# A change to a kernel

A Trainium2 kernel in Tile for eight cores. Each change is traced through the code before it is run; then its result is given, and at the end why.

## The reference

~~~python
import jax, jax.numpy as jnp
from jax import lax
import numpy as np
D_MODEL = 1024
BATCH = 1
SEQ = 1024
DEPTH = 1
D_MIX = D_MODEL
ATTN_HEADS = 8
HEAD_DIM = 64
D_ATTN = ATTN_HEADS * HEAD_DIM
D_CONV = D_MIX - D_ATTN
CONV_GROUPS = 8
CONV_K = 31
DILATED_PATTERNS = ((128, 1), (512, 4), (2048, 16))
BLK = 128
D_FF = 2816
D_IN = 3 * D_ATTN + 2 * D_CONV
EPS = 1e-6
kernel_name = "hybrid_dilated_attn_conformer_conv_macaron"
def _rms(x, g):
    xf = x.astype(jnp.float32)
    y = xf * lax.rsqrt(jnp.mean(xf * xf, axis=-1, keepdims=True) + EPS)
    return (y * g.astype(jnp.float32)).astype(x.dtype)
def _layernorm(x, g, b):
    xf = x.astype(jnp.float32)
    mu = jnp.mean(xf, axis=-1, keepdims=True)
    var = jnp.mean(jnp.square(xf - mu), axis=-1, keepdims=True)
    y = (xf - mu) * lax.rsqrt(var + EPS)
    return (y * g.astype(jnp.float32) + b.astype(jnp.float32)).astype(x.dtype)
def _swiglu(x, w_gate, w_up, w_down):
    return (jax.nn.silu(x @ w_gate) * (x @ w_up)) @ w_down
def _banded_causal_attn(q, k, v, steps):
    Bp, L, H, Dh = q.shape
    N = L // BLK
    qb = q.reshape(Bp, N, BLK, H, Dh)
    kb = k.reshape(Bp, N, BLK, H, Dh)
    vb = v.reshape(Bp, N, BLK, H, Dh)
    def with_prev(a):
        prev = jnp.concatenate([jnp.zeros_like(a[:, :1]), a[:, :-1]], axis=1)
        return jnp.concatenate([prev, a], axis=2)
    kk, vv = with_prev(kb), with_prev(vb)
    s = jnp.einsum('bnqhd,bnkhd->bnhqk', qb, kk,
                   preferred_element_type=jnp.float32) * (Dh ** -0.5)
    qi = jnp.arange(BLK)[:, None]
    ci = jnp.arange(2 * BLK)[None, :]
    dist = BLK + qi - ci
    band = (dist >= 0) & (dist <= steps)
    first = (jnp.arange(N) == 0)[:, None, None] & (ci < BLK)[None]
    mask = band[None] & jnp.logical_not(first)
    s = jnp.where(mask[None, :, None], s, jnp.float32(-1e30))
    m = jnp.max(s, axis=-1, keepdims=True)
    p = jnp.exp(s - m)
    l = jnp.sum(p, axis=-1, keepdims=True)
    o = jnp.einsum('bnhqk,bnkhd->bnqhd', (p / l).astype(v.dtype), vv,
                   preferred_element_type=jnp.float32)
    lse = (m + jnp.log(l))[..., 0]
    return o.reshape(Bp, L, H, Dh), lse.transpose(0, 1, 3, 2).reshape(Bp, L, H)
def _dilated_causal_attn(q, k, v, window, dilation):
    B, S, H, Dh = q.shape
    span = dilation * BLK
    S_pad = -(-S // span) * span
    L = S_pad // dilation
    def strided(a):
        a = jnp.pad(a, ((0, 0), (0, S_pad - S), (0, 0), (0, 0)))
        return a.reshape(B, L, dilation, H, Dh).transpose(0, 2, 1, 3, 4).reshape(B * dilation, L, H, Dh)
    o, lse = _banded_causal_attn(strided(q), strided(k), strided(v), window // dilation)
    o = o.reshape(B, dilation, L, H, Dh).transpose(0, 2, 1, 3, 4).reshape(B, S_pad, H, Dh)[:, :S]
    lse = lse.reshape(B, dilation, L, H).transpose(0, 2, 1, 3).reshape(B, S_pad, H)[:, :S]
    return o, lse
def _conformer_conv(a, gate, conv_w, conv_b, ln_g, ln_b):
    glu = a * jax.nn.sigmoid(gate)
    y = lax.conv_general_dilated(
        glu, conv_w[:, None, :], window_strides=(1,), padding=[(CONV_K - 1, 0)],
        dimension_numbers=('NWC', 'WIO', 'NWC'), feature_group_count=D_CONV)
    y = y + conv_b
    return jax.nn.silu(_layernorm(y, ln_g, ln_b))
def setup_float32(seed: int = 0) -> dict:
    key = jax.random.key(0)
    ks = jax.random.split(key, 20)
    L = DEPTH
    def nrm(k, shape, scale):
        return jax.random.normal(k, shape, jnp.float32) * scale
    def gain(k, shape):
        return 1.0 + 0.02 * jax.random.normal(k, shape, jnp.float32)
    return {
        "x": jax.random.normal(ks[0], (BATCH, SEQ, D_MODEL), jnp.float32),
        "ffn1_norm": gain(ks[1], (L, D_MODEL)),
        "ffn1_w_gate": nrm(ks[2], (L, D_MODEL, D_FF), D_MODEL ** -0.5),
        "ffn1_w_up": nrm(ks[3], (L, D_MODEL, D_FF), D_MODEL ** -0.5),
        "ffn1_w_down": nrm(ks[4], (L, D_FF, D_MODEL), D_FF ** -0.5),
        "mix_norm": gain(ks[5], (L, D_MODEL)),
        "w_in": nrm(ks[6], (L, D_MODEL, D_IN), D_MODEL ** -0.5),
        "q_norm": gain(ks[7], (L, HEAD_DIM)),
        "k_norm": gain(ks[8], (L, HEAD_DIM)),
        "conv_w": nrm(ks[9], (L, CONV_K, D_CONV), CONV_K ** -0.5),
        "conv_b": nrm(ks[10], (L, D_CONV), 0.02),
        "conv_ln_g": gain(ks[11], (L, D_CONV)),
        "conv_ln_b": nrm(ks[12], (L, D_CONV), 0.02),
        "w_out": nrm(ks[13], (L, D_MIX, D_MODEL), D_MIX ** -0.5),
        "ffn2_norm": gain(ks[14], (L, D_MODEL)),
        "ffn2_w_gate": nrm(ks[15], (L, D_MODEL, D_FF), D_MODEL ** -0.5),
        "ffn2_w_up": nrm(ks[16], (L, D_MODEL, D_FF), D_MODEL ** -0.5),
        "ffn2_w_down": nrm(ks[17], (L, D_FF, D_MODEL), D_FF ** -0.5),
    }
def reference_float32(x, ffn1_norm, ffn1_w_gate, ffn1_w_up, ffn1_w_down, mix_norm, w_in, q_norm, k_norm,
              conv_w, conv_b, conv_ln_g, conv_ln_b, w_out, ffn2_norm, ffn2_w_gate, ffn2_w_up,
              ffn2_w_down):
    B, S, _ = x.shape
    h = x
    for l in range(DEPTH):
        h = h + 0.5 * _swiglu(_rms(h, ffn1_norm[l]), ffn1_w_gate[l], ffn1_w_up[l], ffn1_w_down[l])
        u = _rms(h, mix_norm[l]) @ w_in[l]
        q, k, v, ca, cg = jnp.split(
            u, np.cumsum([D_ATTN, D_ATTN, D_ATTN, D_CONV]).tolist(), axis=-1)
        q = _rms(q.reshape(B, S, ATTN_HEADS, HEAD_DIM), q_norm[l])
        k = _rms(k.reshape(B, S, ATTN_HEADS, HEAD_DIM), k_norm[l])
        v = v.reshape(B, S, ATTN_HEADS, HEAD_DIM)
        outs, lses = [], []
        for window, dilation in DILATED_PATTERNS:
            o, lse = _dilated_causal_attn(q, k, v, window, dilation)
            outs.append(o)
            lses.append(lse)
        wts = jax.nn.softmax(jnp.stack(lses, axis=0), axis=0)
        attn = jnp.sum(wts[..., None] * jnp.stack(outs, axis=0), axis=0)
        attn = attn.reshape(B, S, D_ATTN).astype(h.dtype)
        conv = _conformer_conv(ca, cg, conv_w[l], conv_b[l], conv_ln_g[l], conv_ln_b[l])
        h = h + jnp.concatenate([attn, conv], axis=-1) @ w_out[l]
        h = h + 0.5 * _swiglu(_rms(h, ffn2_norm[l]), ffn2_w_gate[l], ffn2_w_up[l], ffn2_w_down[l])
    return h
_drawn_inputs = setup_float32
def setup_float32(seed=0):
    import zlib
    import numpy as np
    out = dict(_drawn_inputs(seed))
    spreads = {}
    factors = {'ffn1_norm': 6.081,
     'mix_norm': 5.854,
     'q_norm': 8.0,
     'k_norm': 8.0,
     'conv_b': 29.312,
     'conv_ln_g': 47.432,
     'conv_ln_b': 56.912,
     'ffn2_norm': 7.826}
    for name, (base, spread) in spreads.items():
        noise = np.random.default_rng([zlib.crc32(name.encode()), seed]).standard_normal(out[name].shape)
        drawn = base * np.exp(spread * noise) if base else spread * noise
        out[name] = __import__('jax').numpy.asarray(drawn.astype(out[name].dtype))
    for name, factor in factors.items():
        out[name] = (out[name] * factor).astype(out[name].dtype)
    return out
def setup_inputs():
    return {k: jnp.asarray(v).astype(jnp.bfloat16) for k, v in setup_float32(0).items()}
def reference(**inputs):
    out = reference_float32(**{k: v.astype(jnp.float32) for k, v in inputs.items()})
    return jax.tree.map(lambda v: v.astype(jnp.bfloat16), out)
~~~

## The kernel

This version passes the check below. Parts that the changes do not touch are left out, as marked.

~~~python
import contextlib
import numpy as np
import ml_dtypes
import concourse.bass as bass
from concourse import mybir
from concourse.replica_groups import get_cc_xor_peer_info, get_hbm_peer
B16 = mybir.dt.bfloat16
F32 = mybir.dt.float32
I32 = mybir.dt.int32
ALU = mybir.AluOpType
ACT = mybir.ActivationFunctionType
AX = mybir.AxisListType
EPS = 1e-6
D = 1024
FF = 2816
FH = FF // 2
GROUPS = [list(range(8))]
PAIRS = ("core_a", "core_b")
ALL = ("core_a", "core_b", "hbm")
def input_shard_spec():
    return {
        "x": (None, PAIRS, None),
        "ffn1_w_gate": (None, None, "hbm"),
        "ffn1_w_up": (None, None, "hbm"),
        "ffn1_w_down": (None, "hbm", None),
        "ffn2_w_gate": (None, None, "hbm"),
        "ffn2_w_up": (None, None, "hbm"),
        "ffn2_w_down": (None, "hbm", None),
    }
def _mask_table():
    t = np.arange(1024)
    off = 7 - t // 128
    inner = t % 128
    p = np.arange(128)[:, None]
    d = 128 * off + p - inner
    c = ((d >= 0) & (d <= 128)).astype(np.int64)
    c += (d >= 0) & (d <= 512) & (d % 4 == 0)
    c += (d >= 0) & (d <= 2048) & (d % 16 == 0)
    return np.array([1e30, 0.0, -np.log(2.0), -np.log(3.0)])[c].astype(np.float32)
def kernel(tc, ins, outs):
# ... lines 41 to 45 left out
    ET = mybir.EngineType
    with contextlib.ExitStack() as st:
        cpool = st.enter_context(tc.sbuf_pool(name="consts", bufs=1))
        wpool = st.enter_context(tc.sbuf_pool(name="weights", bufs=18))
        apool = st.enter_context(tc.sbuf_pool(name="acts", bufs=1))
# ... lines 51 to 53 left out
        def mm_tile(nm):
            return psum.tile([128, 1024], F32, tag="mm", name=nm)
        def h_tile(nm):
            return psum.tile([128, 512], F32, tag="mm", name=nm)
        def f_tile(nm):
            return pst.tile([128, 512], F32, tag="tp", name=nm)
        def tp_tile(nm):
            return pst.tile([128, 1024], B16, tag="tp", name=nm)
        ident = cpool.tile([128, 128], B16, name="ident")
        vec1 = cpool.tile([8, 128], B16, name="vec1")
        nc.gpsimd.dma_start(out=vec1[:], in_=ins["ffn1_norm"][0, :].rearrange("(k p) -> k p", p=128))
        nc.gpsimd.memset(ident[:], 0.0)
        nc.gpsimd.affine_select(
            out=ident[:],
            in_=ident[:],
            compare_op=ALU.not_equal,
            fill=1.0,
            base=0,
            pattern=[[-1, 128]],
            channel_multiplier=1,
        )
        xin = ins["x"]
        xs = [apool.tile([128, D], B16, tag=f"s{i + 1}", name=f"x{i}") for i in range(2)]
        def load_x(engine, i, h):
            cs = slice(512 * h, 512 * h + 512)
            engine.dma_start(out=xs[i][:, cs], in_=xin[0, i * 128 : i * 128 + 128, cs])
        load_x(nc.sync, 0, 0)
        load_x(nc.scalar, 1, 0)
        load_x(nc.scalar, 0, 1)
        x_own = apool.tile([128, D], B16, tag="xo", name="x_own")
        par_pe = nc.tensor.snap(nc.tensor.partition_id() % 2)
        mhalf = cpool.tile([128, 2], F32, name="mhalf")
        nc.gpsimd.memset(mhalf[:], -0.5)
        vecs = cpool.tile([18, 128], B16, name="vecs")
        nc.gpsimd.memset(vecs[:], 0.0)
        for i, nm in ((0, "mix_norm"), (8, "ffn2_norm")):
            nc.gpsimd.dma_start(out=vecs[i : i + 8, :], in_=ins[nm][0, :].rearrange("(k p) -> k p", p=128))
        nc.gpsimd.dma_start(out=vecs[16:17, 0:64], in_=ins["q_norm"][:, :])
        nc.gpsimd.dma_start(out=vecs[17:18, 0:64], in_=ins["k_norm"][:, :])
        loads = {}
        def gate(label, inst):
            tc.add_manual_dep(
                loads[label].ins,
                inst.ins.name,
                mybir.DependencyInfo(mybir.DependencyClass.Sync, mybir.DependencyReason.DATA),
                reason="an exchange goes before this load",
            )
        def load_cols(name, c0, c1, ks, pieces=1, between=None):
            w, n = c1 - c0, ks.stop - ks.start
            t = wpool.tile([128, 2048], B16, tag="w", name="w")
            v = t[:, 0 : n * w].rearrange("p (k f) -> p k f", k=n)
            src = ins[name][0, :, :].rearrange("(k p) f -> p k f", p=128)
            for k in range(0, n, n // pieces):
                k1 = k + n // pieces
                if between and k:
                    between()
                load = nc.sync.dma_start(out=v[:, k:k1, :], in_=src[:, ks.start + k : ks.start + k1, c0:c1])
            loads[name, c0, ks.start] = load
            return v
        def load_rows(name, j0, j1):
            n = j1 - j0
            t = wpool.tile([128, 2048], B16, tag="w", name="w")
            v = t[:, 0 : n * D].rearrange("p (j f) -> p j f", j=n)
            src = ins[name][0, :, :].rearrange("(j p) f -> p j f", p=128)
            loads[name, j0] = nc.sync.dma_start(out=v, in_=src[:, j0:j1, :])
            return v
        ALLK, LO, HI = slice(0, 8), slice(0, 4), slice(4, 8)
        with tc.manual_schedule(engines={ET.SP}):
            f1_g, f1_u = [], []
            for a in range(0, FH, 256):
                b = min(a + 256, FH)
                if a == 0:
                    f1_g.append(load_cols("ffn1_w_gate", a, b, ALLK, 2, lambda: load_x(nc.sync, 1, 1)))
                    f1_u.append(load_cols("ffn1_w_up", a, b, ALLK, 2))
                else:
                    f1_g.append(load_cols("ffn1_w_gate", a, b, ALLK))
                    f1_u.append(load_cols("ffn1_w_up", a, b, ALLK))
            f1_d = [load_rows("ffn1_w_down", a, min(a + 2, 11)) for a in range(0, 11, 2)]
            pid = nc.sync.partition_id()
            par = nc.sync.snap(pid % 2)
            nc.sync.dma_start(out=x_own[:], in_=xin[0, bass.ds(par * 128, 128), :])
            win = {}
            for i, ks in ((0, LO), (1, LO), (0, HI), (1, HI), (3, LO), (3, HI), (4, LO), (4, HI), (2, LO), (2, HI)):
                win[i, ks.start] = load_cols("w_in", 512 * i, 512 * (i + 1), ks)
            mask = cpool.tile([128, 1024], F32, name="mask")
            loads["mask"] = nc.sync.dma_start(out=mask[:], in_=mask_d[:, :])
            convb = cpool.tile([1, 512], B16, name="convb")
            loads["convb"] = nc.sync.dma_start(out=convb[:], in_=ins["conv_b"][:, :])
            lng = cpool.tile([128, 512], B16, name="lng")
            nc.sync.dma_start(out=lng[:], in_=ins["conv_ln_g"][0, :].partition_broadcast(128))
            lnb = cpool.tile([128, 512], B16, name="lnb")
            nc.sync.dma_start(out=lnb[:], in_=ins["conv_ln_b"][0, :].partition_broadcast(128))
            wout = {j: load_rows("w_out", j, j + 2) for j in (4, 6, 0, 2)}
            f2_c = [(0, 512), (512, 1024), (1024, FH)]
            f2_w = {}
            for a, b in f2_c:
                for ks in (LO, HI):
                    for nm in ("gate", "up"):
                        f2_w[nm, a, ks.start] = load_cols("ffn2_w_" + nm, a, b, ks)
            f2_d = [load_rows("ffn2_w_down", a, min(a + 2, 11)) for a in range(0, 11, 2)]
        recv1 = apool.tile([128, D], B16, name="recv1")
        send1 = apool.tile([128, D], B16, tag="s1", name="send1")
        qk_send = apool.tile([128, 8, 128], B16, name="qk_send")
        qk_recv = apool.tile([128, 8, 128], B16, name="qk_recv")
        v_send = apool.tile([128, 8, 66], B16, name="v_send")
        v_recv = apool.tile([128, 8, 66], B16, name="v_recv")
        glu = apool.tile([128, 512], B16, name="glu")
        glu_prev = apool.tile([32, 512], B16, name="glu_prev")
        nc.gpsimd.memset(glu_prev[:], 0.0)
        o_send = apool.tile([128, 8, 64], B16, name="o_send")
        o_recv = apool.tile([128, 8, 64], B16, name="o_recv")
        h2x = apool.tile([128, D], B16, name="h2x")
        send2 = [apool.tile([128, 512], B16, name=f"send2_{i}") for i in range(2)]
        recv2 = [apool.tile([128, 512], B16, name=f"recv2_{i}") for i in range(2)]
        g_cols = [(256 * g, 256 * g + 256) for g in range(4)]
        NG = len(g_cols)
        gat = [apool.tile([128, 8, b - a], B16, name=f"gat{i}") for i, (a, b) in enumerate(g_cols)]
        G = apool.tile([128, 8, 160], B16, name="G")
        A2A = "R P S F -> S P R F"
        ones16 = cpool.tile([1, 128], B16, name="ones16")
        nc.vector.memset(ones16[:], 1.0)
        filler = cpool.tile([128, 512], B16, name="filler")
        nc.vector.memset(filler[:], 1.0)
        def keep_busy(n, tile=f_tile):
            ps = tile("ps_idle")
            for _ in range(n):
                nc.tensor.matmul(ps[:], filler[:, 0:128], filler[:], start=True, stop=True)
        gain1 = cpool.tile([128, 8], F32, name="gain1")
        gains = cpool.tile([128, 18], F32, name="gains")
        gqk = cpool.tile([64, 1], F32, name="gqk")
        cdiag = cpool.tile([128, 8, 16, 64], B16, name="cdiag")
        dummy = cpool.tile([128, 1], F32, name="dummy")
        def preload(func):
            nc.scalar.activation(dummy[:], mhalf[:, 0:1], func, scale=0.0)
        def evac_dve(dst, tp, g, ks):
            n = ks.stop - ks.start
            nc.vector.tensor_tensor(
                dst[:, ks, :],
                tp[:, ks.start * 128 : ks.stop * 128].rearrange("p (k t) -> p k t", t=128),
                g[:, ks].unsqueeze(2).broadcast_to([128, n, 128]),
                ALU.mult,
            )
        def evac_act(dst, tp, g, ks):
            for k in range(ks.start, ks.stop):
                nc.scalar.activation(dst[:, k, :], tp[:, k * 128 : (k + 1) * 128], ACT.Copy, scale=g[:, k : k + 1])
        def transposes(tp, src, ks):
            for k in range(ks.start, ks.stop):
                cs = slice(k * 128, (k + 1) * 128)
                nc.tensor.transpose(tp[:, cs], src[:, cs], ident[:])
        shared = [recv1, qk_recv, v_recv, glu_prev, o_recv, h2x] + recv2 + gat
        with tc.collective(
            replica_groups=GROUPS,
            shared_outs=[t[:] for t in shared],
            sems=9 + NG,
        ) as cc, tc.manual_schedule(engines={ET.PE, ET.DVE, ET.Activation}):
            s_pair, s_qk, s_v, s_glu, s_o, s_h2 = cc.sems[:6]
# ... lines 210 to 212 left out
            def to_peer(dst, src, sem):
                for arm in tc.SwitchCoreId([ET.Pool], n=128):
                    peer = get_hbm_peer(arm.pa)
                    cc.remote_dma(
                        dst,
                        src,
                        remote_sem=sem,
                        pid=peer.peer_pid,
                        routing_id=peer.peer_routing_id,
                        dma_engine_mask=peer.peer_dma_mask,
                    )
                cc.wait_inc(sem, 16, acquire=[dst])
# ... lines 225 to 240 left out
            def to_first(t, sem, last):
                for arm in tc.SwitchCoreId([ET.Pool], n=128):
                    r = arm.logical % 8
                    if r:
# ... lines 245 to 254 left out
                        if last:
                            cc.wait_inc(
                                s_sent,
                                NG * first.peer_dma_mask.bit_count(),
                                acquire_for_writing=[g[:, 0, :] for g in gat],
                                block_collective=True,
                            )
                    else:
                        masks = [get_cc_xor_peer_info(arm.logical + i, i).peer_dma_mask for i in range(1, 8)]
                        cc.wait_inc(sem, sum(m.bit_count() for m in masks), acquire=[t[:, 1:8, :]])
            keep_busy(4, h_tile)
            preload(ACT.Silu)
            xT = apool.tile([128, 8, 256], B16, tag="a4", name="xT")
            ssx = tpool.tile([128, 2], F32, tag="ss2", name="ssx")
            vx = tpool.tile([128, 2], F32, tag="vx", name="vx")
            rx = tpool.tile([128, 2], F32, tag="rx", name="rx")
            def x_half(h):
                ks = (LO, HI)[h]
                for i in range(2):
                    tp = tp_tile("tp_x")
                    transposes(tp, xs[i][:, ks.start * 128 : ks.stop * 128], LO)
                    if (h, i) == (0, 0):
                        tpv = tp_tile("tp_vec1")
                        nc.tensor.transpose(tpv[:, 0:8], vec1[:], ident[0:8, 0:8])
                        nc.vector.tensor_copy(gain1[:], tpv[:, 0:8])
                    evac = evac_act if (ks, i) == (HI, 0) else evac_dve
                    evac(xT[:, ks, 128 * i : 128 * i + 128], tp, gain1[:, ks], LO)
            x_half(0)
            keep_busy(1, h_tile)
            def x_squares():
                for i in range(2):
                    junk = tpool.tile([128, D], B16, tag="t2", bufs=4, name="junk")
                    nc.scalar.activation(junk[:], xs[i][:], ACT.Square, accum_out=ssx[:, i : i + 1])
                nc.gpsimd.tensor_scalar(vx[:], ssx[:], 1.0 / D, EPS, ALU.mult, ALU.add)
                nc.gpsimd.tensor_tensor(rx[:], vx[:], mhalf[:], ALU.pow)
            eye2 = cpool.tile([128, 64], B16, name="eye2")
            nc.gpsimd.dma_start(out=eye2[:], in_=eye2_d[:, :])
            cw_raw = cpool.tile([31, 512], B16, name="cw_raw")
            nc.gpsimd.dma_start(out=cw_raw[:], in_=ins["conv_w"][0, :, :])
            nc.gpsimd.memset(v_send[:], 1.0)
            nc.gpsimd.memset(G[64:128, :, 157:160], 0.0)
            diag = tpool.tile([128, 2, 256], B16, tag="dr", bufs=1, name="diag")
            R = apool.tile([128, 256], F32, name="R")
            def diagonal(dst, r, i):
                ts = slice(128 * i, 128 * i + 128)
                nc.vector.tensor_scalar(dst[:, 0, ts], ident[:], r[:, i : i + 1], None, ALU.mult)
                nc.vector.scalar_tensor_tensor(
                    dst[:, 1, ts], ident[:], r[:, i : i + 1], dst[:, 0, ts], ALU.mult, ALU.subtract
                )
            def spread(ps, d):
                for n in range(2):
                    nc.tensor.matmul(ps[:, 0:256], filler[:, 0:128], d[:, n, :], start=n == 0, stop=n == 1)
            def row_scales():
                for i in range(2):
                    diagonal(diag, rx, i)
                ps = h_tile("ps_r")
                spread(ps, diag)
                nc.vector.tensor_copy(R[:], ps[:, 0:256])
            def tables():
                tpv = psum.tile([128, 256], B16, tag="mm", name="tp_vecs")
                nc.tensor.transpose(tpv[:, 0:18], vecs[:], ident[0:18, 0:18])
                nc.vector.tensor_copy(gains[:], tpv[:, 0:18])
                nc.vector.tensor_scalar(gqk[:], gains[0:64, 16:17], gains[0:64, 17:18], -0.125, ALU.mult, ALU.mult)
            cwp = cpool.tile([128, 8, 16], B16, name="cwp")
            def conv_tables():
                nc.vector.memset(cwp[:], 0.0)
                tpw = psum.tile([128, 256], B16, tag="mm", name="tp_cw")
                for m in range(4):
                    nc.tensor.transpose(
                        tpw[:, 32 * m : 32 * m + 31], cw_raw[:, 128 * m : 128 * m + 128], ident[0:31, 0:31]
                    )
                taps = tpw[:, 0:128].rearrange("p (m i two) -> p m i two", m=4, two=2)
                pairs = cwp[:].rearrange("p (m g) i -> p m g i", g=2)
                for g in range(2):
                    ch = slice(64 * g, 64 * g + 64)
                    nc.vector.tensor_copy(pairs[0:64, :, g, :], taps[ch, :, :, 0])
                    nc.vector.tensor_copy(pairs[64:128, :, g, 0:15], taps[ch, :, 0:15, 1])
                for g in range(8):
                    nc.gpsimd.tensor_tensor(
                        cdiag[:, g, :, :],
                        eye2[:].unsqueeze(1).broadcast_to([128, 16, 64]),
# ... lines 336 to 338 left out
            hT = [apool.tile([128, 256], B16, name=f"hT{j}") for j in range(11)]
            def gate_up(js, between=None):
# ... lines 341 to 344 left out
                for g, j, ks in order:
# ... lines 346 to 352 left out
                    for k in range(ks.start, ks.stop):
                        nc.tensor.matmul(
                            out[j][:, g, :], wt[:, k, o : o + 128], xT[:, k, :], start=k == 0, stop=k == 7
                        )
                return out
            def swiglu(j, v):
                gr = tpool.tile([128, 256], F32, tag="gr", name="gr")
                nc.vector.tensor_tensor(gr[:], v[:, 0, :], R[:], ALU.mult)
                sg = tpool.tile([128, 256], B16, tag="sg", name="sg")
                nc.scalar.activation(sg[:], gr[:], ACT.Silu)
                ur = tpool.tile([128, 256], F32, tag="ur", name="ur")
                nc.vector.tensor_tensor(ur[:], v[:, 1, :], R[:], ALU.mult)
                nc.vector.tensor_tensor(hT[j][:], sg[:], ur[:], ALU.mult)
# ... lines 366 to 376 left out
            def down1(ps, i, h, js=range(11)):
                ts = bass.ds(par_pe * 128 if i else 128 - par_pe * 128, 128)
                for j in js:
                    nc.tensor.matmul(
                        ps[:],
                        hT[j][:, ts],
                        f1_d[j // 2][:, j % 2, h * 512 : (h + 1) * 512],
                        start=j == 0,
                        stop=j == 10,
                    )
            preload(ACT.Sqrt)
            psp = [h_tile(f"ps_dp{h}") for h in range(2)]
            for js in (range(0, 8), range(8, 11)):
                down1(psp[0], 0, 0, js)
                if 0 in js:
                    down1(psp[1], 0, 1, js)
            nc.scalar.activation(send1[:, 0:512], psp[0][:], ACT.Copy, scale=0.5)
            down1(psp[1], 0, 1, range(8, 11))
            gate(("w_in", 512, 4), nc.vector.tensor_scalar(send1[:, 512:1024], psp[1][:], 0.5, None, ALU.mult))
# ... lines 396 to 398 left out
            xr = apool.tile([128, D], F32, tag="a4", name="xr")
            h1 = apool.tile([128, D], B16, name="h1")
            ss2 = tpool.tile([128, 2], F32, tag="ss2", name="ss_h1")
            h1T = apool.tile([128, 8, 128], B16, tag="tt", name="h1T")
# ... lines 403 to 405 left out
            for h in range(2):
# ... lines 407 to 418 left out
                junk = tpool.tile([128, D], B16, tag="t2", bufs=4, name="junk")
                nc.scalar.activation(junk[:, cs], h1[:, cs], ACT.Square, accum_out=ss2[:, h : h + 1])
            v1 = apool.tile([128, 3], F32, name="v1")
            r1 = apool.tile([128, 2], F32, name="r1")
            nc.gpsimd.tensor_tensor(v1[:, 0:1], ss2[:, 0:1], ss2[:, 1:2], ALU.add)
            nc.gpsimd.tensor_scalar(v1[:, 1:2], v1[:, 0:1], 1.0 / D, EPS, ALU.mult, ALU.add)
            nc.gpsimd.tensor_tensor(r1[:, 0:1], v1[:, 1:2], mhalf[:, 0:1], ALU.pow)
            nc.gpsimd.tensor_scalar(r1[:, 1:2], r1[:, 0:1], 0.5, None, ALU.mult)
            nc.gpsimd.tensor_scalar(v1[:, 2:3], v1[:, 1:2], EPS, None, ALU.mult)
            def win_mm(dst, i, ks=ALLK, c0=0, c1=512):
                for k in range(ks.start, ks.stop):
                    nc.tensor.matmul(
                        dst, h1T[:, k, :], win[i, k // 4 * 4][:, k % 4, c0:c1], start=k == 0, stop=k == 7
                    )
            psq, psk0, psk1 = h_tile("ps_q"), h_tile("ps_k0"), f_tile("ps_k1")
            ssq = [apool.tile([128, n], F32, name=f"ssq{i}") for i, n in enumerate((8, 4, 4))]
            parts = [(0, psq[:], 0, 512), (1, psk0[:, 0:256], 0, 256), (1, psk1[:, 0:256], 256, 512)]
            def qk_mm(n, ks):
                i, src, c0, c1 = parts[n]
                win_mm(src, i, ks, c0, c1)
            def qk_squares(n):
                i, src, c0, c1 = parts[n]
                sq = tpool.tile([128, 512], F32, tag="f2", bufs=2, name="sq")
                nc.scalar.activation(sq[:, 0 : c1 - c0], src, ACT.Square)
                nc.vector.reduce_sum(ssq[n][:], sq[:, 0 : c1 - c0].rearrange("p (h d) -> p h d", d=64), AX.X)
            def qk_root(n):
                nc.scalar.activation(ssq[n][:], ssq[n][:], ACT.Sqrt, scale=1.0 / 64, bias=v1[:, 2:3])
                nc.vector.reciprocal(ssq[n][:], ssq[n][:])
            def qk_scale(n):
                i, src, c0, c1 = parts[n]
                return nc.vector.tensor_tensor(
                    qk_send[:, c0 // 64 : c1 // 64, 64 * i : 64 * i + 64],
                    src.rearrange("p (h d) -> p h d", d=64),
                    ssq[n][:].unsqueeze(2).broadcast_to([128, (c1 - c0) // 64, 64]),
                    ALU.mult,
                )
# ... lines 455 to 460 left out
                qk_mm(n, HI)
            qk_squares(0)
            qk_squares(1)
            qk_root(0)
            qk_scale(0)
            qk_root(1)
            qk_squares(2)
            qk_scale(1)
            qk_root(2)
            gate("mask", qk_scale(2))
            inc = cc.remote_dma_broadcast_einops(qk_recv[:], qk_send[:], remote_sem=s_qk, rearrange=A2A)
            cc.wait_inc(s_qk, inc, acquire=[qk_recv[:]])
            preload(ACT.Exp)
            psca, pscg = f_tile("ps_ca"), f_tile("ps_cg")
            win_mm(psca[:], 3)
            win_mm(pscg[:], 4)
            th = tpool.tile([128, 512], F32, tag="f2", bufs=2, name="th")
            ca = tpool.tile([128, 512], F32, tag="f2", bufs=2, name="ca")
            nc.scalar.activation(ca[:], psca[:], ACT.Copy, scale=r1[:, 1:2])
            nc.scalar.activation(th[:], pscg[:], ACT.Tanh, scale=r1[:, 1:2])
            gate("convb", nc.vector.scalar_tensor_tensor(glu[:], th[:], 1.0, ca[:], ALU.add, ALU.mult))
            to_next(glu_prev[:], glu[96:128, :], s_glu)
            Gv = G[:].rearrange("p (m g) t -> p m g t", g=2)
            def conv_transposes(src, n):
                tp = tp_tile("tp_g")
                for m in range(4):
                    nc.tensor.transpose(tp[:, n * m : n * m + n], src[:, 128 * m : 128 * m + 128], ident[0:n, 0:n])
                return tp[:, 0 : 4 * n].rearrange("p (m t) -> p m t", m=4)
            def conv_evac(tp, g, odd, i):
                ch, dst = slice(64 * g, 64 * g + 64), slice(64 * odd, 64 * odd + 64)
                c0 = 30 * i - odd * i
                n, t0 = (128, 0) if i else (32, 2 + odd)
                return Gv[dst, :, g, c0 : c0 + n - t0], tp[ch, :, t0:n]
            psv = f_tile("ps_v")
            win_mm(psv[:], 2, slice(0, 4))
            qT = apool.tile([64, 1024], B16, name="qT")
            kT = apool.tile([64, 1024], B16, name="kT")
            tps = []
            for b0, b1 in ((0, 6), (6, 8)):
                tp = tp_tile("tp_qk")
                for b in range(b0, b1):
                    nc.tensor.transpose(tp[:, (b - b0) * 128 : (b - b0 + 1) * 128], qk_recv[:, b, :], ident[:])
                tps.append(tp)
            nc.vector.tensor_copy(kT[:, 0:768], tps[0][64:128, 0:768])
            nc.scalar.activation(qT[:, 768:1024], tps[1][0:64, 0:256], ACT.Copy, scale=gqk[:])
            nc.vector.tensor_copy(kT[:, 768:1024], tps[1][64:128, 0:256])
            nc.scalar.activation(qT[:, 0:768], tps[0][0:64, 0:768], ACT.Copy, scale=gqk[:])
            win_mm(psv[:], 2, slice(4, 6))
            tpg = [conv_transposes(glu, 128) for g in range(2)]
            for odd in range(2):
                nc.scalar.activation(*conv_evac(tpg[0], 0, odd, 1), ACT.Copy)
                nc.vector.tensor_copy(*conv_evac(tpg[1], 1, odd, 1))
            win_mm(psv[:], 2, slice(6, 8))
            gate(
                ("w_out", 4),
                nc.scalar.activation(
                    v_send[:, :, 0:64], psv[:].rearrange("p (h d) -> p h d", d=64), ACT.Copy, scale=r1[:, 0:1]
                ),
            )
            inc = cc.remote_dma_broadcast_einops(v_recv[:], v_send[:], remote_sem=s_v, rearrange=A2A)
            cc.wait_inc(s_v, inc, acquire=[v_recv[:]])
            pcs = [f_tile("ps_conv")]
            conv_steps = iter([(g, i) for g in range(8) for i in (0, 8)])
            def conv_start():
                h = len(pcs) - 1
                c0, c1 = ((0, 384), (384, 512))[h]
                nc.tensor.matmul(pcs[h][:, 0 : c1 - c0], ones16[:], convb[:, c0:c1], start=True, stop=False)
            def conv_half():
                g, i0 = next(conv_steps)
                if (g, i0) == (6, 0):
                    pcs.append(f_tile("ps_conv2"))
                    conv_start()
                c0 = 64 * (g % 6)
                for i in range(i0, i0 + 8):
                    nc.tensor.matmul(
                        pcs[g // 6][:, c0 : c0 + 64],
                        G[:, g, 2 * i : 2 * i + 128],
                        cdiag[:, g, i, :],
                        start=False,
                        stop=(g, i) in ((5, 15), (7, 15)),
                    )
            mn = apool.tile([128, 8], F32, name="mn")
            def scores(qb):
                W = 128 * (qb + 1)
                ps = mm_tile("ps_s")
                for n0 in range(0, W, 512):
                    n1 = min(W, n0 + 512)
                    nc.tensor.matmul(ps[:, n0:n1], qT[:, qb * 128 : (qb + 1) * 128], kT[:, n0:n1], start=True, stop=True)
                pss[qb] = ps
            def add_mask(qb):
                W = 128 * (qb + 1)
                ps = pss[qb]
                sms[qb] = sm = tpool.tile([128, D], F32, tag="sm", bufs=3, name="sm")
                nc.vector.tensor_tensor_reduce(
                    sm[:, 0:W], ps[:, 0:W], mask[:, 1024 - W : 1024], 1.0, 3.0e38, ALU.add, ALU.min, mn[:, qb : qb + 1]
                )
            def weights(qb):
                W = 128 * (qb + 1)
                p[qb] = tpool.tile([128, D], B16, tag="t2", bufs=4, name="p")
                nc.scalar.activation(p[qb][:, 0:W], sms[qb][:, 0:W], ACT.Exp, scale=-1.0, bias=mn[:, qb : qb + 1])
            po, pts, flipped = {}, {}, {}
            def flip(*qbs):
                tp = tp_tile("tp_p")
                pt = tpool.tile([128, D], B16, tag="pt", bufs=3, name="pt")
                W = 0
                for qb in qbs:
                    pts[qb] = pt[:, W : W + 128 * (qb + 1)]
                    for kb in range(qb + 1):
                        nc.tensor.transpose(tp[:, W : W + 128], p[qb][:, 128 * kb : 128 * kb + 128], ident[:])
                        W += 128
                flipped[qbs[0]] = pt, tp, W
            def evac_p(qb):
                pt, tp, W = flipped[qb]
                nc.vector.tensor_copy(pt[:, 0:W], tp[:, 0:W])
            def evac_p_act(qb):
                pt, tp, W = flipped[qb]
                nc.scalar.activation(pt[:, 0:W], tp[:, 0:W], ACT.Copy)
            def values(qb):
                h, pt = qb // 4, pts[qb]
                if h not in po:
                    po[h] = pst.tile([128, 4, 65], F32, tag="tp", name="ps_o")
                for kb in range(qb + 1):
                    nc.tensor.matmul(
                        po[h][:, qb % 4, :],
                        pt[:, kb * 128 : (kb + 1) * 128],
                        v_recv[:, kb, 0:65],
                        start=kb == 0,
                        stop=kb == qb,
                    )
            def normalise(h):
                rl = tpool.tile([128, 4], F32, tag="rl", name="rl")
                nc.vector.reciprocal(rl[:], po[h][:, :, 64])
                return nc.vector.tensor_tensor(
                    o_send[:, 4 * h : 4 * h + 4, :],
                    po[h][:, :, 0:64],
                    rl[:].unsqueeze(2).broadcast_to([128, 4, 64]),
                    ALU.mult,
                )
            z = tpool.tile([128, 512], F32, tag="f2", bufs=2, name="z")
            stats = tpool.tile([128, 12], F32, tag="stats", name="stats")
            def conv_stats(h):
                nc.vector.bn_stats(stats[:, 6 * h : 6 * h + 6], pcs[h][:, 0 : 384 - 256 * h])
            def layernorm():
                mv = tpool.tile([128, 2], F32, tag="mv", name="mv")
                nc.vector.bn_aggr(mv[:], stats[:])
                vl = tpool.tile([128, 2], F32, tag="vl", name="vl")
                nc.gpsimd.tensor_scalar(vl[:, 0:1], mv[:, 1:2], EPS, None, ALU.add)
                nc.gpsimd.tensor_tensor(vl[:, 1:2], vl[:, 0:1], mhalf[:, 0:1], ALU.pow)
                return mv, vl
            def centre(h):
                cs = (slice(0, 384), slice(384, 512))[h]
                nc.vector.scalar_tensor_tensor(
                    z[:, cs], pcs[h][:, 0 : cs.stop - cs.start], mv[:, 0:1], lng[:, cs], ALU.subtract, ALU.mult
                )
            def affine(vl, cs):
                nc.vector.scalar_tensor_tensor(z[:, cs], z[:, cs], vl[:, 1:2], lnb[:, cs], ALU.mult, ALU.add)
            p, sms, pss = {}, {}, {}
            def conv_prev():
                tpg.append(conv_transposes(glu_prev, 32))
            def conv_prev_evac(g):
                for odd in range(2):
                    nc.scalar.activation(*conv_evac(tpg[2], g, odd, 0), ACT.Copy)
            steps = {
                "b": conv_start,
# ... lines 625 to 636 left out
            def run(program):
                for step in program.split():
                    done = steps[step[0]](*map(int, step[1:]))
                return done
# ... lines 641 to 651 left out
            cat = apool.tile([128, 8, 128], B16, name="cat")
            of = o_recv[:].rearrange("p s f -> p (s f)")
            for i in range(2):
                tp = tp_tile("tp_o")
                transposes(tp, of[:, 256 * i : 256 * i + 256], slice(0, 2))
                src = tp[:, 0:256].rearrange("p (k t) -> p k t", k=2)
                nc.scalar.activation(cat[:, 2 * i : 2 * i + 2, :], src, ACT.Copy)
            mv, vl = layernorm()
            for i in range(2):
                centre(i)
            zc = tpool.tile([128, 512], B16, tag="zc", bufs=1, name="zc")
# ... lines 663 to 667 left out
            def wout_mm(h, ks):
                cs = slice(h * 512, (h + 1) * 512)
                for k in ks:
                    nc.tensor.matmul(psw[h][:], cat[:, k, :], wout[k // 2 * 2][:, k % 2, cs], start=k == 0, stop=k == 7)
            wout_mm(0, (0, 1, 2, 3))
            for i in range(2):
# ... lines 674 to 677 left out
                if i:
                    nc.scalar.activation(cat[:, 6:8, :], src, ACT.Copy)
                else:
                    nc.vector.tensor_copy(cat[:, 4:6, :], src)
            wout_mm(0, (4, 5, 6, 7))
            h2 = apool.tile([128, D], B16, tag="s2", name="h2")
            ss2 = tpool.tile([128, 2], F32, tag="ss2", name="ss_h2")
            h2T = apool.tile([128, 8, 256], B16, tag="a4", name="h2T")
            h2T_of = [h2T[:, :, 128 * i : 128 * i + 128] for i in range(2)]
            v2 = apool.tile([128, 4], F32, name="v2")
            r2 = apool.tile([128, 2], F32, name="r2")
            def residual2(c0, c1):
                cs = slice(c0, c1)
                c = c0 // 512 * 512
                return nc.vector.tensor_tensor(h2[:, cs], psw[c0 // 512][:, c0 - c : c1 - c], h1[:, cs], ALU.add)
            def own_tokens(i):
                tp = tp_tile("tp_h2")
                k = 2 * i
                transposes(tp, h2[:, k * 128 : k * 128 + 256], slice(0, 2))
                evac = evac_dve if i % 2 else evac_act
                evac(h2T_of[1][:, k : k + 2, :], tp, gains[:, 8 + k : 10 + k], slice(0, 2))
# ... lines 699 to 707 left out
            for h in range(2):
                cs = slice(h * 512, (h + 1) * 512)
                junk = tpool.tile([128, D], B16, tag="t2", bufs=4, name="junk")
                nc.scalar.activation(junk[:, cs], h2[:, cs], ACT.Square, accum_out=ss2[:, h : h + 1])
            nc.gpsimd.tensor_tensor(v2[:, 0:1], ss2[:, 0:1], ss2[:, 1:2], ALU.add)
            nc.gpsimd.tensor_scalar(v2[:, 1:2], v2[:, 0:1], 1.0 / D, EPS, ALU.mult, ALU.add)
            nc.gpsimd.tensor_tensor(r2[:, 1:2], v2[:, 1:2], mhalf[:, 0:1], ALU.pow)
            h2h = apool.tile([128, 11, 256], B16, tag="hid", name="h2h")
            def gate_up2(c, i, between=None):
                a, b = f2_c[c]
                ps = mm_tile("ps_f2")
                for ks in (LO, HI):
                    for o, nm in ((0, "gate"), (512, "up")):
                        for k in range(ks.start, ks.stop):
                            nc.tensor.matmul(
                                ps[:, o : o + b - a],
                                h2T_of[i][:, k, :],
# ... lines 725 to 731 left out
            def partner_tokens():
                for h in range(2):
                    tp = tp_tile("tp_h2x")
                    transposes(tp, h2x[:, 512 * h : 512 * h + 512], LO)
                    ks = (LO, HI)[h]
                    if h == 0:
                        evac_act(h2T_of[0][:, ks, :], tp, gains[:, 8:12], LO)
                    else:
                        evac_dve(h2T_of[0][:, ks, :], tp, gains[:, 12:16], LO)
            def swiglu2(c, i, ps):
                w = f2_c[c][1] - f2_c[c][0]
                sg = tpool.tile([128, 512], B16, tag="gr", name="sg2")
                nc.scalar.activation(sg[:, 0:w], ps[:, 0:w], ACT.Silu, scale=r2[:, i : i + 1])
                hh = tpool.tile([128, 512], B16, tag="ur", name="hh")
                nc.vector.scalar_tensor_tensor(
                    hh[:, 0:w], ps[:, 512 : 512 + w], r2[:, i : i + 1], sg[:, 0:w], ALU.mult, ALU.mult
                )
                return hh
            def to_hidden(c, i, hh):
                a, b = f2_c[c]
                tph = tp_tile("tp_h")
                transposes(tph, hh, slice(0, (b - a) // 128))
                src = tph[:, 0 : b - a].rearrange("p (k t) -> p k t", t=128)
                dst = h2h[:, a // 128 : b // 128, 128 * i : 128 * i + 128]
                if i:
                    nc.scalar.activation(dst, src, ACT.Copy)
                else:
                    nc.vector.tensor_copy(dst, src)
            R2 = apool.tile([128, 256], F32, tag="R", name="R2")
            def spread_scales2():
                ps = f_tile("ps_r2")
                spread(ps, diag)
                nc.scalar.activation(R2[:], ps[:, 0:256], ACT.Copy)
            def gate_up_block(j, v, ts=slice(0, 256)):
                c = min(j // 4, 2)
                a = f2_c[c][0]
                o = 128 * j - a
                for g, nm in enumerate(("gate", "up")):
                    for k in range(8):
                        nc.tensor.matmul(
                            v[:, g, ts],
                            f2_w[nm, a, k // 4 * 4][:, k % 4, o : o + 128],
# ... lines 774 to 777 left out
            def swiglu_block(j, v, ts=slice(0, 256)):
                gr = tpool.tile([128, 256], F32, tag="gr", name="gr")
                nc.vector.tensor_tensor(gr[:, ts], v[:, 0, ts], R2[:, ts], ALU.mult)
                sg = tpool.tile([128, 256], B16, tag="sg", name="sg")
                nc.scalar.activation(sg[:, ts], gr[:, ts], ACT.Silu)
                ur = tpool.tile([128, 256], F32, tag="ur", name="ur")
                nc.vector.tensor_tensor(ur[:, ts], v[:, 1, ts], R2[:, ts], ALU.mult)
                nc.vector.tensor_tensor(h2h[:, j, ts], sg[:, ts], ur[:, ts], ALU.mult)
            diag = tpool.tile([128, 2, 256], B16, tag="dr", bufs=1, name="diag")
            ps = gate_up2(0, 1, (lambda: (own_tokens(2), own_tokens(3)), partner_tokens))
            hh_own = swiglu2(0, 1, ps)
            junk = tpool.tile([128, D], B16, tag="t2", bufs=4, name="junk")
            nc.scalar.activation(junk[:], h2x[:], ACT.Square, accum_out=v2[:, 2:3])
            nc.gpsimd.tensor_scalar(v2[:, 3:4], v2[:, 2:3], 1.0 / D, EPS, ALU.mult, ALU.add)
            nc.gpsimd.tensor_tensor(r2[:, 0:1], v2[:, 3:4], mhalf[:, 0:1], ALU.pow)
            ps = mm_tile("ps_gu2")
            v = [ps[:, 512 * n : 512 * n + 512] for n in range(2)] + [None] * 9
            partner = slice(0, 128)
            for j in range(11):
# ... lines 797 to 812 left out
                if j == 3:
                    swiglu_block(3, v[3], partner)
            def down2(dst, i, c0, c1, js=range(11)):
                for j in js:
                    nc.tensor.matmul(
                        dst,
                        h2h[:, j, i * 128 : (i + 1) * 128],
                        f2_d[j // 2][:, j % 2, c0:c1],
                        start=j == 0,
                        stop=j == 10,
                    )
            def partner_half(h):
                ps = f_tile("ps_p2")
                cs = (h * 512, h * 512 + 512)
                down2(ps[:], 0, *cs)
                nc.scalar.activation(send2[h][:], ps[:], ACT.Copy, scale=0.5)
                to_peer(recv2[h][:], send2[h][:], s_r2[h])
            xr2 = [apool.tile([128, 512], F32, tag=("xo", "tt")[i], name=f"xr2_{i}") for i in range(2)]
            rows = out[0, :, :].rearrange("(r p) f -> p r f", p=128)
            partner_half(0)
            for g, (a, b) in enumerate(g_cols):
# ... lines 834 to 841 left out
                with tc.If(pid == 0):
                    nc.sync.dma_start(out=rows[:, :, cs], in_=gat[g][:])
                if g == 0:
                    partner_half(1)
~~~

## The check

Each version is built for the chip and then run in the instruction-level simulator with its race detector on. The run must end, and the outputs must be finite and agree with the reference within bounds. A version can fail by a data race, a semaphore race, a deadlock, NaN or inf, wrong values, a read of memory that it has not written, or a refusal by the build. The simulator fills memory that was never written with NaN and refuses most reads of bytes that still belong to an earlier tile. Tile gives a tile its slot at its first write; tiles of one tag take their slots in the order in which the code first writes them, while other ready work may be reordered; a deadlock over slots is found when the kernel is built. The race detector takes semaphore waits and drains, with what follows from them, as order. Queue order serves between TensorE's matmuls and transposes, except in the row-tile case below; on another engine it does not order a compute instruction's write after an earlier compute instruction's read, whatever the distance. It also counts as data races, when nothing orders them, two engines on one PSUM bank and 32-partition quadrant, reads included; two matmuls from different row tiles of one tiling mode into one bank and quadrant; and two Pool instructions in which different Q7 cores both read or both write the same 16 partitions, the cores being counted from each operand's start partition. A wait on an engine's compute instruction covers its earlier compute instructions. Most reads of SBUF or PSUM bytes last written under another tensor's name are refused, padding included.

## Change 1, to the kernel above

~~~diff
--- before.py
+++ after.py
@@ -90,6 +90,10 @@
             nc.gpsimd.dma_start(out=vecs[i : i + 8, :], in_=ins[nm][0, :].rearrange("(k p) -> k p", p=128))
         nc.gpsimd.dma_start(out=vecs[16:17, 0:64], in_=ins["q_norm"][:, :])
         nc.gpsimd.dma_start(out=vecs[17:18, 0:64], in_=ins["k_norm"][:, :])
+        convb = cpool.tile([128, 512], B16, name="convb")
+        nc.gpsimd.memset(convb[:], 0.0)
+        qT = apool.tile([128, 1024], B16, name="qT")
+        kT = apool.tile([128, 1024], B16, name="kT")
         loads = {}
         def gate(label, inst):
             tc.add_manual_dep(
@@ -137,8 +141,7 @@
                 win[i, ks.start] = load_cols("w_in", 512 * i, 512 * (i + 1), ks)
             mask = cpool.tile([128, 1024], F32, name="mask")
             loads["mask"] = nc.sync.dma_start(out=mask[:], in_=mask_d[:, :])
-            convb = cpool.tile([1, 512], B16, name="convb")
-            loads["convb"] = nc.sync.dma_start(out=convb[:], in_=ins["conv_b"][:, :])
+            loads["convb"] = nc.sync.dma_start(out=convb[0:1, :], in_=ins["conv_b"][:, :])
             lng = cpool.tile([128, 512], B16, name="lng")
             nc.sync.dma_start(out=lng[:], in_=ins["conv_ln_g"][0, :].partition_broadcast(128))
             lnb = cpool.tile([128, 512], B16, name="lnb")
@@ -170,8 +173,6 @@
         gat = [apool.tile([128, 8, b - a], B16, name=f"gat{i}") for i, (a, b) in enumerate(g_cols)]
         G = apool.tile([128, 8, 160], B16, name="G")
         A2A = "R P S F -> S P R F"
-        ones16 = cpool.tile([1, 128], B16, name="ones16")
-        nc.vector.memset(ones16[:], 1.0)
         filler = cpool.tile([128, 512], B16, name="filler")
         nc.vector.memset(filler[:], 1.0)
         def keep_busy(n, tile=f_tile):
@@ -292,6 +293,8 @@
             cw_raw = cpool.tile([31, 512], B16, name="cw_raw")
             nc.gpsimd.dma_start(out=cw_raw[:], in_=ins["conv_w"][0, :, :])
             nc.gpsimd.memset(v_send[:], 1.0)
+            nc.gpsimd.memset(qT[64:128, :], 0.0)
+            nc.gpsimd.memset(kT[64:128, :], 0.0)
             nc.gpsimd.memset(G[64:128, :, 157:160], 0.0)
             diag = tpool.tile([128, 2, 256], B16, tag="dr", bufs=1, name="diag")
             R = apool.tile([128, 256], F32, name="R")
@@ -493,18 +496,16 @@
                 return Gv[dst, :, g, c0 : c0 + n - t0], tp[ch, :, t0:n]
             psv = f_tile("ps_v")
             win_mm(psv[:], 2, slice(0, 4))
-            qT = apool.tile([64, 1024], B16, name="qT")
-            kT = apool.tile([64, 1024], B16, name="kT")
             tps = []
             for b0, b1 in ((0, 6), (6, 8)):
                 tp = tp_tile("tp_qk")
                 for b in range(b0, b1):
                     nc.tensor.transpose(tp[:, (b - b0) * 128 : (b - b0 + 1) * 128], qk_recv[:, b, :], ident[:])
                 tps.append(tp)
-            nc.vector.tensor_copy(kT[:, 0:768], tps[0][64:128, 0:768])
-            nc.scalar.activation(qT[:, 768:1024], tps[1][0:64, 0:256], ACT.Copy, scale=gqk[:])
-            nc.vector.tensor_copy(kT[:, 768:1024], tps[1][64:128, 0:256])
-            nc.scalar.activation(qT[:, 0:768], tps[0][0:64, 0:768], ACT.Copy, scale=gqk[:])
+            nc.vector.tensor_copy(kT[0:64, 0:768], tps[0][64:128, 0:768])
+            nc.scalar.activation(qT[0:64, 768:1024], tps[1][0:64, 0:256], ACT.Copy, scale=gqk[:])
+            nc.vector.tensor_copy(kT[0:64, 768:1024], tps[1][64:128, 0:256])
+            nc.scalar.activation(qT[0:64, 0:768], tps[0][0:64, 0:768], ACT.Copy, scale=gqk[:])
             win_mm(psv[:], 2, slice(4, 6))
             tpg = [conv_transposes(glu, 128) for g in range(2)]
             for odd in range(2):
@@ -524,7 +525,7 @@
             def conv_start():
                 h = len(pcs) - 1
                 c0, c1 = ((0, 384), (384, 512))[h]
-                nc.tensor.matmul(pcs[h][:, 0 : c1 - c0], ones16[:], convb[:, c0:c1], start=True, stop=False)
+                nc.tensor.matmul(pcs[h][:, 0 : c1 - c0], filler[:, 0:128], convb[:, c0:c1], start=True, stop=False)
             def conv_half():
                 g, i0 = next(conv_steps)
                 if (g, i0) == (6, 0):
~~~

### Trace

1. The hunks, in order.
 - Hunk 1 declares `convb` as [128, 512] bf16 in `cpool`, zeroes it from Pool, and declares `qT` and `kT` as [128, 1024] bf16 in `apool`.
 - Hunk 2 drops the [1, 512] `convb`; its load now writes `convb[0:1, :]`.
 - Hunk 3 drops `ones16` and its DVE memset.
 - Hunk 4 adds Pool memsets of `qT[64:128, :]` and `kT[64:128, :]`, between those of `v_send` and `G[64:128, :, 157:160]`.
 - Hunk 5 drops the [64, 1024] declarations; the four evacuations name `[0:64, ...]`.
 - Hunk 6 makes `conv_start` multiply `filler[:, 0:128]` instead of `ones16[:]` by `convb[:, c0:c1]`.
 - Not in the diff but affected: `scores` slices `qT[:, ...]` and `kT[:, ...]`, so its contraction grows from 64 to 128 partitions.

2. Space. `convb` takes 512 × 2 = 1024 bytes per partition before and after, because an allocation reserves its bytes on every partition whatever its row count. `qT` and `kT` take 2048 bytes per partition each, as before. `ones16` goes, so 256 bytes are freed. No tag is shared with a newly moved tile: `qT`, `kT` and `convb` carry their own names in pools with `bufs=1`, so an earlier first write displaces nobody. Space cannot fail from this.

3. `convb` contents. Which bytes does `conv_start` read now? For h = 0 it reads `convb[:, 0:384]` on 128 partitions, for h = 1 `convb[:, 384:512]`. `nc.gpsimd.memset(convb[:], 0.0)` writes all 128 × 512 elements, then `convb[0:1, :]` receives the [1, 512] source `ins["conv_b"][:, :]`. Shapes agree. Rows 1 to 127 stay 0.0 and row 0 holds the bias. Every byte has a writer under the name `convb`.

4. Order of those two writes. Could the zeroing land after the load and erase row 0? The memset is traced first and the DMA overlaps it on partition 0, a write after a write on one tile; Tile tracks that and puts a semaphore wait on the SP queue before the DMA. The DMA in turn must have its completion seen before the matmul reads `convb`, another tracked dependence. Nothing rests on queue order between engines.

5. Can that wait close a cycle? SP runs in written order. The load of `convb` already waits, through `gate("convb", ...)`, for the DVE product that fills `glu`. The extra wait is for a Pool memset that follows only the early constants and small loads of `vec1` and `vecs`. The memset has no input and its slot has no previous owner, so it waits on nothing that SP delivers after `convb`. No cycle forms.

6. The bias value. `filler` is [128, 512], filled with 1.0 by `nc.vector.memset(filler[:], 1.0)`; no printed line writes it again. The product lhsT.T @ rhs gives, for each token and channel c, 1.0 × bias[c] + 127 × (1.0 × 0.0) = bias[c]. Formerly it was the single-row product 1.0 × bias[c]. Output shape is [128, 384] or [128, 128], in the same PSUM tile with `start=True`. The following `conv_half` matmuls accumulate with `start=False` as before. Both operands begin at partition 0 and span 128 rows, so the bias matmul now has the full row extent of the `G`/`cdiag` matmuls that follow it into that bank. The row-tile hazard is not raised.

7. `ones16`. Is another reader left? In the printed lines only `conv_start` named it. The omitted lines cannot be inspected, but they are not altered. The removed memset had no explicit wait paired with it; `filler`'s DVE memset remains and the matmul's dependence moves to it. That memset is already needed by `keep_busy(4, h_tile)`, much earlier.

8. `qT` and `kT` coverage. ACT writes `qT[0:64, 768:1024]` and `qT[0:64, 0:768]`; DVE writes `kT[0:64, 0:768]` and `kT[0:64, 768:1024]`. Pool writes `[64:128, 0:1024]` of each. Together these are 128 × 1024 elements per tile, with no hole and no overlap. Sources remain `tps[n][0:64]` for q and `tps[n][64:128]` for k, 64 partitions each; `gqk` is [64, 1], matching the 64 output partitions. DVE's input and output partition starts are those of the old form, because the old 64-row tile also began at partition 0.

9. `scores` by hand. For qb = 0, W = 128: one matmul with `qT[:, 0:128]` and `kT[:, 0:128]`. For qb = 4, W = 640: column pieces 0:512 and 512:640. For qb = 7, W = 1024: 0:512 and 512:1024, each within one 2 KiB bank. Each score is the old sum over 64 rows plus 64 products 0.0 × 0.0 = 0. The zeros are written on both sides, so unwritten NaN cannot enter. The matmul reads the Pool halves, so Tile must also wait for Pool; those memsets come long before the exchange of `qk_recv`, and dependence tracking supplies the wait rather than time.

10. Pool neighbours. Could the memsets at partition 64 race with another Pool instruction? Counted from the operand's start, core 0 takes partitions 64 to 79, while in `memset(v_send[:], 1.0)` core 4 takes them. The Trainium skill's GPSIMD page warns that consecutive Pool instructions are no barrier between cores; the harm it names is through bytes handed from one core to another. Here `v_send`, `qT`, `kT` and `G` are separate tiles with separate bytes. The three half-height memsets all start at 64, so between them each core keeps its own partitions. Before the change, the full-height `v_send` memset already stood next to the half-height `G` one; that pairing of starts gains copies, not a new kind. No Pool instruction in the printed lines later reads or writes `qT` or `kT`, and `convb` has one Pool access. The hazard does not materialise.

11. Legality and engine order. Pool memsets of bf16 in SBUF at partitions 0 and 64 touch no PSUM. Matmul operands are bf16 in SBUF with at most 128 stationary columns and 512 moving columns. PE, DVE and ACT keep their written order, minus one DVE memset. Declaring the tiles before the collective block takes no slot there; the first writes of `qT` and `kT` are inside it, and neither is in `shared`. Semaphore counts such as `9 + NG` are untouched.

12. Weighing. The change pads two contractions to 128 rows with zeros, and each padded row has a written zero on at least one side and finite data on the other. The riskiest new access is `scores` reading `qT` and `kT` rows 64 to 127, closed by `nc.gpsimd.memset(qT[64:128, :], 0.0)` and its `kT` twin. Next comes the load into `convb[0:1, :]` after the memset, closed by the tracked overlap. The remaining doubt is how the Pool core rule treats the half-height memsets. The forecast is a pass.

Verdict before the run: it passes the check (chance of passing: 93 in 100).

### Result

The version passed the check.

## Why change 1 passed

A near version gave wrong values:

~~~text
AssertionError: relative error 1.581101e-01 > 2e-2
assert 0.15811009762724013 < 0.02
~~~

From that version to this one:

~~~diff
--- before.py
+++ after.py
@@ -92,4 +92,5 @@
         nc.gpsimd.dma_start(out=vecs[17:18, 0:64], in_=ins["k_norm"][:, :])
         convb = cpool.tile([128, 512], B16, name="convb")
+        nc.gpsimd.memset(convb[:], 0.0)
         qT = apool.tile([128, 1024], B16, name="qT")
         kT = apool.tile([128, 1024], B16, name="kT")
@@ -293,5 +294,4 @@
             nc.gpsimd.dma_start(out=cw_raw[:], in_=ins["conv_w"][0, :, :])
             nc.gpsimd.memset(v_send[:], 1.0)
-            nc.gpsimd.memset(convb[:], 0.0)
             nc.gpsimd.memset(qT[64:128, :], 0.0)
             nc.gpsimd.memset(kT[64:128, :], 0.0)
~~~

The risky place is the order of the two writes to `convb`. `nc.gpsimd.memset(convb[:], 0.0)` covers all 128 rows, and the load then fills `convb[0:1, :]` with the bias. Tile derives a dependence from the order in which the code writes the accesses, so the memset must be written before the `dma_start`. Here it stands just after the tile is declared, ahead of the SP block that holds the load.

In the near version the memset stood after `nc.gpsimd.memset(v_send[:], 1.0)`, which the code reaches after the load. The same write-after-write tracking then put the zeroing behind the load, so row 0 became zero as well. `conv_start` multiplied ones by zeros and the bias vanished. Nothing raced and every byte was written, so the run ended with finite values and "relative error 1.581101e-01 > 2e-2". The message names no tensor; the moved memset is the only line that differs.

The deciding rule comes from the code, read with Tile's tracking of dependences in traced order. The other padding holds because rows 64 to 127 of `qT` and `kT` are zeroed, and the evacuations write only `[0:64, ...]`, so no order between those writes matters.

The trace in hindsight. Step 4 decided it: it asked "Could the zeroing land after the load and erase row 0?" and closed it with "The memset is traced first and the DMA overlaps it on partition 0". That is exactly the line order by which the near version differs. Step 6's sum, bias[c] plus 127 zero products, recounts correctly, as do the coverage in step 8 and the column pieces in step 9. The pass settles the doubt that step 12 leaves about half-height Pool memsets, for the checker only; a chip was not run. Step 7 noted left-out lines for `ones16`; the build's success shows that no reader remained.

To carry over. When a tile is padded by a whole-tile memset and a load fills part of it, check that the memset is written before the load: Tile keeps the written order, so a later memset erases the data without any race.
